# A change to a kernel

A Trainium2 kernel in Tile. Each change is traced through the code before it is run; then its result is given, and at the end why.

## The inputs

From the reference program:

~~~python
D_MODEL = 1024
BATCH = 1
SEQ = 512
DEPTH = 2
HEAD_DIM = 64
GRID_W = 64
N_MEM = 256
A_HEADS = 8
A_WIDTH = A_HEADS * HEAD_DIM
A_GROUPS = ((128, 1), (512, 4), (2048, 16))
BAND_BLOCK = 64
B_HEADS = 8
B_WIDTH = B_HEADS * HEAD_DIM
B_DECAY_LORA = 64
B_ICLR_LORA = 64
B_GN_EPS = 64e-5
B_MIX_COLS = 3 * B_WIDTH + 2 * B_DECAY_LORA + 2 * B_ICLR_LORA
C_HEADS = 8
C_KV_HEADS = 2
C_REP = C_HEADS // C_KV_HEADS
C_WIDTH = C_HEADS * HEAD_DIM
C_KV_WIDTH = C_KV_HEADS * HEAD_DIM
ROPE_THETA = 10000.0
D_HEADS = 4
D_VDIM = 2 * HEAD_DIM
D_QK_WIDTH = D_HEADS * 2 * HEAD_DIM
D_V_WIDTH = D_HEADS * D_VDIM
M_HEADS = 4
M_WIDTH = M_HEADS * HEAD_DIM
NUM_BUCKETS = 32
REL_MAX_DISTANCE = 1024
QBLK = 128
N_BRANCHES = 5
A_SPLIT = (A_WIDTH, A_WIDTH, A_WIDTH, A_WIDTH)
B_SPLIT = (B_WIDTH, B_WIDTH, B_WIDTH, 2 * B_DECAY_LORA, 2 * B_ICLR_LORA, B_WIDTH)
C_SPLIT = (C_WIDTH, C_KV_WIDTH, C_KV_WIDTH, C_WIDTH)
D_SPLIT = (D_QK_WIDTH, D_QK_WIDTH, D_V_WIDTH, D_V_WIDTH)
~~~

The reference program's inputs, by name, type and shape:

~~~text
x: float32 [1, 512, 1024]
mem: float32 [1, 256, 1024]
ln_in_g: float32 [1024]
ln_in_b: float32 [1024]
rel_bias: float32 [32, 12]
w_in: float32 [2, 1024, 8192]
shift_mu: float32 [2, 2, 1792]
rwkv_w0: float32 [2, 2, 512]
rwkv_w_up: float32 [2, 2, 64, 512]
rwkv_a0: float32 [2, 2, 512]
rwkv_a_up: float32 [2, 2, 64, 512]
rwkv_k_k: float32 [2, 512]
rwkv_k_a: float32 [2, 512]
rwkv_r_k: float32 [2, 8, 64]
rwkv_ln_g: float32 [2, 512]
rwkv_ln_b: float32 [2, 512]
c_qnorm_g: float32 [2, 64]
c_knorm_g: float32 [2, 64]
d_lambda: float32 [2, 4, 64]
d_subln_g: float32 [2, 128]
w_mem_kv: float32 [2, 1024, 512]
w_branch: float32 [2, 2304, 1024]
w_gate: float32 [2, 1024, 5120]
b_gate: float32 [2, 5120]
w_out: float32 [2, 1024, 1024]
ln_g: float32 [2, 1024]
ln_b: float32 [2, 1024]
~~~

## The kernel

This version passes the check below.

~~~python
from contextlib import ExitStack
import numpy as np
import concourse.bass as bass
import concourse.tile as tile
from concourse import mybir
from concourse._compat import with_exitstack
F32 = mybir.dt.float32
F32R = mybir.dt.float32r
AF = mybir.ActivationFunctionType
ALU = mybir.AluOpType
PSUM = bass.MemoryType.PSUM
AX = mybir.AxisListType
L = 2
S = 512
OB = 4
EB = 2
HP = 5000
F0 = 4
DM = 1024
ALPHA = (2 * L) ** 0.25
CDEC = float(np.exp(-0.5))
_CW = {}
_off = 0
for _n, _w in (("ident", 128), ("bones", 128), ("ones", 128), ("perm", 128),
               ("mr0", 64), ("mr1", 64), ("mm0", 128), ("mm1", 128), ("mo0", 128), ("mo1", 128),
               ("rst", 512)):
    _CW[_n] = (_off, _w)
    _off += _w
NCST = _off
_PW = {}
_off = 0
for _n, _w in (("bg", 40), ("mu0", 14), ("mu1", 14), ("w0", 8), ("a0", 8), ("kk", 4), ("ka", 4),
               ("rk", 4), ("lng", 4), ("lnb", 4), ("qn", 1), ("kn", 1), ("sub", 1)):
    _PW[_n] = (_off, _w)
    _off += _w
NPAR = _off
@with_exitstack
def encoder_kernel(ctx: ExitStack, tc: tile.TileContext, x, mem, ln_in, rel_bias, w_in, par, w_up, a_up,
                   d_lambda, w_mem, w_branch, w_gate, w_out, lnp, cst, cossin, onehot, cnt, wid, out, dbg=None):
    nc = tc.nc
    dbg = dbg or {}
    const = ctx.enter_context(tc.tile_pool(name="const", bufs=1))
    big = ctx.enter_context(tc.tile_pool(name="big", bufs=1))
    wp = ctx.enter_context(tc.tile_pool(name="wp", bufs=1))
    pp = ctx.enter_context(tc.tile_pool(name="pp", bufs=1, space=PSUM))
    def ps_g():
        return pp.tile([128, 512], F32, name="pg", tag="pg", bufs=2)
    def ps_s():
        return pp.tile([128, 512], F32, name="psc", tag="psc", bufs=2)
    def ps_t():
        return pp.tile([128, 512], F32, name="pt", tag="pt", bufs=2)
    def ps_o():
        return pp.tile([128, 512], F32, name="po", tag="pm", bufs=2)
    def ps_m():
        return pp.tile([128, 512], F32, name="pm", tag="pm", bufs=2)
    mm = nc.tensor.matmul
    act = nc.scalar.activation
    tt = nc.vector.tensor_tensor
    ts = nc.vector.tensor_scalar
    stt = nc.vector.scalar_tensor_tensor
    def f(t):
        return t.bitcast(F32)
    def dump(name, ap, idx=None):
        if name in dbg:
            d = dbg[name] if idx is None else dbg[name][idx]
            nc.sync.dma_start(out=d, in_=ap)
    cs_t = const.tile([128, NCST], F32, name="cst")
    nc.sync.dma_start(out=cs_t, in_=cst)
    def C(n):
        o, w = _CW[n]
        return cs_t[:, o:o + w]
    ident = C("ident")
    eps_t = const.tile([128, 3], F32, name="eps")
    nc.vector.memset(eps_t[:, 0:1], 1e-5)
    nc.vector.memset(eps_t[:, 1:2], 1e-6)
    nc.vector.memset(eps_t[:, 2:3], 64e-5)
    wid_t = const.tile([128, 8, 32], F32, name="wid")
    nc.sync.dma_start(out=wid_t.rearrange("p a b -> p (a b)"), in_=wid)
    EPS5, EPS6, EPSG = eps_t[:, 0:1], eps_t[:, 1:2], eps_t[:, 2:3]
    scr_h = nc.dram_tensor("scr_h", [S, DM], F32, kind="Internal").ap()
    scr_tab = nc.dram_tensor("scr_tab", [12, 1024], F32, kind="Internal").ap()
    scr_toe = nc.dram_tensor("scr_toe", [12, 128, 1024], F32, kind="Internal").ap()
    scr_kv = nc.dram_tensor("scr_kv", [L, 4, 128, 256], F32, kind="Internal").ap()
    scr_o = nc.dram_tensor("scr_o", [18, 128, 2, S], F32, kind="Internal").ap()
    def split_w(src, n):
        raw = wp.tile([128, 1024], F32, name="wraw", tag="wraw", bufs=2)[:, :n]
        nc.sync.dma_start(out=raw, in_=src)
        r = []
        for o in range(0, n, 512):
            w = min(512, n - o)
            hi = wp.tile([128, 512], F32R, name="whi", tag="whi", bufs=4)[:, :w]
            lo = wp.tile([128, 512], F32R, name="wlo", tag="wlo", bufs=4)[:, :w]
            nc.scalar.copy(hi, raw[:, o:o + w])
            tt(lo, raw[:, o:o + w], f(hi), ALU.subtract)
            r.append((hi, lo))
        return r
    def wk(w, k, c=128):
        j, o = divmod(k * c, 512)
        return w[j][0][:, o:o + c], w[j][1][:, o:o + c]
    def gemm3(ps, pairs):
        n = len(pairs)
        for i, (ah, al, bh, bl) in enumerate(pairs):
            mm(ps, ah, bh, start=(i == 0), stop=False)
            mm(ps, ah, bl, start=False, stop=False)
            mm(ps, al, bh, start=False, stop=(i == n - 1))
    def new_hT():
        return big.tile([128, 2, 8, S], F32R, name="hT", tag="hT", bufs=1)
    def proj(ps, l, blk, hT):
        w = split_w(w_in[l, blk], 1024)
        gemm3(ps, [(*wk(w, k), hT[:, 0, k, :], hT[:, 1, k, :]) for k in range(8)])
    def split2(hi, lo, src, scale=None):
        if scale is None:
            nc.scalar.copy(hi, src)
            tt(lo, src, f(hi), ALU.subtract)
        else:
            act(hi, src, AF.Copy, scale=scale)
            stt(lo, src, scale, f(hi), ALU.mult, ALU.subtract)
    def layernorm(pool, xt, t, gb, hT, dst):
        st = pool.tile([128, 2, 6], F32, name="lnst", tag="lnst", bufs=2)
        for i in range(2):
            nc.vector.bn_stats(out=st[:, i, :], in_=xt[:, i * 512:(i + 1) * 512])
        mv = pool.tile([128, 2], F32, name="lnmv", tag="lnmv", bufs=2)
        nc.vector.bn_aggr(out=mv, in_=st)
        rs = pool.tile([128, 2], F32, name="lnrs", tag="lnrs", bufs=2)
        act(rs[:, 0:1], mv[:, 1:2], AF.Ln, bias=EPS5)
        act(rs[:, 0:1], rs[:, 0:1], AF.Exp, scale=-0.5)
        ts(rs[:, 1:2], mv[:, 0:1], rs[:, 0:1], -1.0, ALU.mult, ALU.mult)
        h = pool.tile([128, DM], F32, name="lnh", tag="lnh", bufs=2)
        act(h, xt, AF.Identity, scale=rs[:, 0:1], bias=rs[:, 1:2])
        tt(h, h, gb[:, 0, :], ALU.mult)
        tt(h, h, gb[:, 1, :], ALU.add)
        nc.sync.dma_start(out=dst[t * 128:(t + 1) * 128, :], in_=h)
        if hT is None:
            return
        for j in range(2):
            ps = ps_t()
            for i in range(4):
                nc.tensor.transpose(ps[:, i * 128:(i + 1) * 128], h[:, (4 * j + i) * 128:(4 * j + i + 1) * 128], ident)
            sl = slice(t * 128, (t + 1) * 128)
            pv = ps.rearrange("p (k t) -> p k t", k=4)
            hi = hT[:, 0, 4 * j:4 * j + 4, sl]
            lo = hT[:, 1, 4 * j:4 * j + 4, sl]
            nc.scalar.copy(hi, pv)
            tt(lo, pv, f(hi), ALU.subtract)
    def load_gb(pool, src):
        gb = pool.tile([128, 2, DM], F32, name="lngb", tag="lngb", bufs=1)
        nc.sync.dma_start(out=gb, in_=bass.AP(src.tensor, src.offset, [[0, 128], [DM, 2], [1, DM]]))
        return gb
    hT = new_hT()
    with tc.tile_pool(name="init", bufs=1) as ip:
        gb = load_gb(ip, ln_in)
        for t in range(4):
            xt = ip.tile([128, DM], F32, name="xt", tag="xt", bufs=2)
            nc.sync.dma_start(out=xt, in_=x[t * 128:(t + 1) * 128, :])
            layernorm(ip, xt, t, gb, hT, scr_h)
        rb = ip.tile([32, 12], F32, name="rb", tag="rb")
        nc.sync.dma_start(out=rb, in_=rel_bias)
        oh = ip.tile([32, 1024], F32, name="oh", tag="oh")
        nc.sync.dma_start(out=oh, in_=onehot)
        ct = ip.tile([12, 1024], F32, name="ct", tag="ct")
        nc.sync.dma_start(out=ct, in_=cnt)
        tab = ip.tile([12, 1024], F32, name="tab", tag="tab")
        for i in range(2):
            ps = ps_m()
            sl = slice(i * 512, (i + 1) * 512)
            mm(ps[0:12, :], rb, oh[:, sl], start=True, stop=True)
            stt(tab[:, sl], ps[0:12, :], -1.0, ct[:, sl], ALU.mult, ALU.subtract)
        nc.sync.dma_start(out=scr_tab, in_=tab)
        for h in range(12):
            nc.sync.dma_start(out=scr_toe[h], in_=bass.AP(scr_tab.tensor, h * 1024, [[0, 128], [1, 1024]]))
        mT = ip.tile([128, 2, 8, 256], F32R, name="mT", tag="mT")
        for t in range(2):
            mt = ip.tile([128, DM], F32, name="xt", tag="xt", bufs=2)
            nc.sync.dma_start(out=mt, in_=mem[t * 128:(t + 1) * 128, :])
            for j in range(2):
                ps = ps_t()
                for i in range(4):
                    nc.tensor.transpose(ps[:, i * 128:(i + 1) * 128],
                                        mt[:, (4 * j + i) * 128:(4 * j + i + 1) * 128], ident)
                sl = slice(t * 128, (t + 1) * 128)
                pv = ps.rearrange("p (k t) -> p k t", k=4)
                split2(mT[:, 0, 4 * j:4 * j + 4, sl], mT[:, 1, 4 * j:4 * j + 4, sl], pv)
        for l in range(L):
            for b in range(4):
                w = split_w(w_mem[l, b], 1024)
                ps = ps_g()
                gemm3(ps[:, :256], [(*wk(w, k), mT[:, 0, k, :], mT[:, 1, k, :]) for k in range(8)])
                kv = ip.tile([128, 256], F32, name="kv", tag="kv", bufs=2)
                nc.scalar.copy(kv, ps[:, :256])
                nc.sync.dma_start(out=scr_kv[l, b], in_=kv)
    for l in range(L):
        par_t = const.tile([128, NPAR], F32, name="par", tag="par", bufs=2)
        nc.sync.dma_start(out=par_t, in_=par[l])
        def P(n, i=0, w=1, par_t=par_t):
            o, _ = _PW[n]
            return par_t[:, o + i:o + i + w]
        hb = const.tile([128, 40], F32, name="hb", tag="hb", bufs=2)
        ts(hb, P("bg", 0, 40), 0.5, None, ALU.mult)
        ot = []
        y = [None] * 8
        def new_o():
            return big.tile([128, 2, S], F32R, name="o", tag="o", bufs=OB)
        def finish_o(pool, of, out=False):
            t = pool.tile([128, 2, S], F32R, name="os", tag="os", bufs=2) if out else new_o()
            split2(t[:, 0, :], t[:, 1, :], of)
            return t
        def silu2(pool, l, blk, bufs=2):
            ps = ps_g()
            proj(ps, l, blk, hT)
            g2 = pool.tile([128, S], F32, name="g2", tag="g2", bufs=bufs)
            act(g2, ps, AF.Tanh, scale=0.5)
            stt(g2, g2, 1.0, ps, ALU.add, ALU.mult)
            return g2
        K0 = (0, 4, 8, 12, 16)
        def spill(br, i, t):
            nc.sync.dma_start(out=scr_o[K0[br] + i], in_=f(t))
        def reload(br, n):
            r = []
            for i in range(n):
                t = new_o()
                nc.gpsimd.dma_start(out=t, in_=scr_o[K0[br] + i])
                r.append(t)
            return r
        def branch_steps(br, os, nk):
            k0 = K0[br]
            if os is None:
                os = reload(br, nk)
            for db in range(8):
                ps = ps_g()
                w = split_w(w_gate[l, br * 8 + db], 1024)
                gemm3(ps, [(*wk(w, k), hT[:, 0, k, :], hT[:, 1, k, :]) for k in range(8)])
                gt = wp.tile([128, S], F32, name="gt", tag="gt", bufs=2)
                i = br * 8 + db
                act(gt, ps, AF.Tanh, scale=0.5, bias=hb[:, i:i + 1])
                yield
                ps = ps_g()
                w = split_w(w_branch[l, db, :, k0 * 128:(k0 + nk) * 128], nk * 128)
                gemm3(ps, [(*wk(w, k), os[k][:, 0, :], os[k][:, 1, :]) for k in range(nk)])
                if y[db] is None:
                    y[db] = big.tile([128, S], F32, name="y", tag="y", bufs=8)
                    stt(y[db], gt, 1.0, ps, ALU.add, ALU.mult)
                else:
                    stt(gt, gt, 1.0, ps, ALU.add, ALU.mult)
                    tt(y[db], y[db], gt, ALU.add)
                yield
        def branch(br, os):
            for _ in branch_steps(br, os, len(os)):
                pass
        with tc.tile_pool(name=f"att{l}", bufs=1) as at:
            def tile_of(n, shape, dt, bufs):
                return at.tile(shape, dt, name=n, tag=n, bufs=bufs)
            def qk_parts(src, scale, nm, n=S):
                t = at.tile([128, 2, S], F32R, name=nm, tag=nm, bufs=2)
                split2(t[:, 0, :n], t[:, 1, :n], src, scale)
                return t
            def score(ps, q, k, r0, qb, nk, kr=None):
                kr = r0 if kr is None else kr
                qh = q[r0:r0 + 64, 0, qb * 128:(qb + 1) * 128]
                ql = q[r0:r0 + 64, 1, qb * 128:(qb + 1) * 128]
                kh = k[kr:kr + 64, 0, :nk]
                kl = k[kr:kr + 64, 1, :nk]
                mm(ps[:, :nk], qh, kh, start=True, stop=False)
                mm(ps[:, :nk], ql, kh, start=False, stop=False)
                mm(ps[:, :nk], qh, kl, start=False, stop=True)
            def softmax(ps, nk, bias=None, norm=True):
                st = tile_of("sst", [128, 4], F32, 6)
                p = tile_of("p", [128, S], F32, 5)[:, :nk]
                if bias is not None:
                    nc.vector.tensor_tensor_reduce(out=p, in0=ps[:, :nk], in1=bias, scale=1.0, scalar=3.0e38,
                                                   op0=ALU.add, op1=ALU.min, accum_out=st[:, 0:1])
                    src = p
                else:
                    nc.vector.tensor_reduce(out=st[:, 0:1], in_=ps[:, :nk], axis=AX.X, op=ALU.min)
                    src = ps[:, :nk]
                act(p, src, AF.Exp, scale=-1.0, bias=st[:, 0:1], accum_out=st[:, 1:2])
                nc.vector.reciprocal(st[:, 2:3], st[:, 1:2])
                if norm:
                    ts(p, p, st[:, 2:3], None, ALU.mult)
                return p, st
            def pv(po, ps4, nkb, vwin, first, last):
                for kb in range(nkb):
                    pt = ps_t()
                    for qb in range(4):
                        nc.tensor.transpose(pt[:, qb * 128:(qb + 1) * 128], ps4[qb][:, kb * 128:(kb + 1) * 128], ident)
                    pT = tile_of("pT", [128, 2, S], F32R, 2)
                    split2(pT[:, 0, :], pT[:, 1, :], pt)
                    vh, vl = vwin(kb)
                    s0 = first and kb == 0
                    s1 = last and kb == nkb - 1
                    mm(po, vh, pT[:, 0, :], start=s0, stop=False)
                    mm(po, vh, pT[:, 1, :], start=False, stop=False)
                    mm(po, vl, pT[:, 0, :], start=False, stop=s1)
            def v_tok(vT, nkb):
                pt = ps_t()
                for kb in range(nkb):
                    nc.tensor.transpose(pt[:, kb * 128:(kb + 1) * 128], vT[:, kb * 128:(kb + 1) * 128], ident)
                return pt.rearrange("p (k c) -> p k c", c=128)[:, :nkb]
            def v_pair(pv3, nkb):
                v = tile_of("v", [128, 2, 4, 192], F32R, 2)
                for i in range(2):
                    nc.gpsimd.memset(f(v[:, i, :, 64:128]), 0.0)
                def halves(a):
                    return a[:, :, 0:64], a[:, :, 128:192]
                for c in range(2):
                    sl = slice(c * 128, c * 128 + 64)
                    src = pv3[:, :, c * 64:c * 64 + 64]
                    split2(v[:, 0, :nkb, sl], v[:, 1, :nkb, sl], src)
                return v
            def out_gate(po, g2, out=False):
                of = tile_of("of", [128, S], F32, 2)
                stt(of, po, 0.5, g2, ALU.mult, ALU.mult)
                return finish_o(at, of, out)
            def load_bias(h):
                b = tile_of("bias", [128, 896], F32, 2)
                nc.sync.dma_start(out=b, in_=bass.AP(scr_toe.tensor, h * 131072 + 127, [[1023, 128], [1, 896]]))
                return b
            oA = []
            for hp in range(4):
                ps = ps_g()
                proj(ps, l, hp, hT)
                q = qk_parts(ps, -0.125, "q")
                ps = ps_g()
                proj(ps, l, 4 + hp, hT)
                k = qk_parts(ps, None, "k")
                ps = ps_g()
                proj(ps, l, 8 + hp, hT)
                vT = tile_of("vT", [128, S], F32, 1)
                nc.scalar.copy(vT, ps)
                v = v_pair(v_tok(vT, 4), 4)
                po = ps_o()
                for i in range(2):
                    b = load_bias(2 * hp + i)
                    p4 = []
                    for qb in range(4):
                        ps = ps_s()
                        score(ps, q, k, 64 * i, qb, S)
                        p, _ = softmax(ps, S, b[:, 384 - 128 * qb:896 - 128 * qb])
                        p4.append(p)
                    pv(po, p4, 4, lambda kb: (v[:, 0, kb, 64 * i:64 * i + 128], v[:, 1, kb, 64 * i:64 * i + 128]),
                       i == 0, i == 1)
                g2 = silu2(at, l, 12 + hp)
                oA.append(out_gate(po, g2))
                dump("oA%d" % l, f(oA[-1][:, 0, :]), hp)
            branch(0, oA)
            cos_t = tile_of("cos", [128, 2, S], F32, 1)
            nc.sync.dma_start(out=cos_t, in_=cossin)
            def rotated(blk, gain):
                ps = ps_g()
                proj(ps, l, blk, hT)
                t = tile_of("qf", [128, S], F32, 2)
                nc.scalar.copy(t, ps)
                sq = tile_of("of", [128, S], F32, 2)
                act(sq, ps, AF.Square)
                ss = ps_m()
                mm(ss, C("bones"), sq, start=True, stop=True)
                act(sq, ss, AF.Ln, scale=1.0 / 64, bias=EPS6)
                act(sq, sq, AF.Exp, scale=-0.5)
                stt(t, t, gain, sq, ALU.mult, ALU.mult)
                rot = ps_m()
                mm(rot, C("perm"), t, start=True, stop=True)
                r = tile_of("of", [128, S], F32, 2)
                tt(r, rot, cos_t[:, 1, :], ALU.mult)
                tt(t, t, cos_t[:, 0, :], ALU.mult)
                tt(t, t, r, ALU.add)
                return t
            kf = rotated(38, P("kn"))
            kd = []
            for g in range(2):
                t = tile_of("k", [128, 2, S], F32R, 2)
                own, oth = slice(64 * g, 64 * g + 64), slice(64 - 64 * g, 128 - 64 * g)
                src = kf[own, :]
                nc.scalar.copy(t[own, 0, :], src)
                nc.scalar.copy(t[oth, 0, :], src)
                tt(t[own, 1, :], src, f(t[own, 0, :]), ALU.subtract)
                tt(t[oth, 1, :], src, f(t[own, 0, :]), ALU.subtract)
                kd.append(t)
            ps = ps_g()
            proj(ps, l, 39, hT)
            vT = tile_of("vT", [128, S], F32, 1)
            nc.scalar.copy(vT, ps)
            v3 = v_tok(vT, 4)
            vc = []
            for c in range(2):
                t = tile_of("v", [128, 2, 4, 192], F32R, 2)
                nc.gpsimd.memset(f(t[:, :, :, 0:64]), 0.0)
                nc.gpsimd.memset(f(t[:, :, :, 128:192]), 0.0)
                split2(t[:, 0, :, 64:128], t[:, 1, :, 64:128], v3[:, :, c * 64:c * 64 + 64])
                vc.append(t)
            for b in range(4):
                q = qk_parts(rotated(34 + b, P("qn")), -0.125, "q")
                g = b // 2
                po = ps_o()
                for i in range(2):
                    p4 = []
                    for qb in range(4):
                        ps = ps_s()
                        score(ps, q, kd[g], 64 * i, qb, S)
                        p, _ = softmax(ps, S)
                        p4.append(p)
                    o0 = 64 - 64 * i
                    pv(po, p4, 4, lambda kb: (vc[g][:, 0, kb, o0:o0 + 128], vc[g][:, 1, kb, o0:o0 + 128]), i == 0, i == 1)
                g2 = silu2(at, l, 40 + b)
                t = out_gate(po, g2, True)
                spill(2, b, t)
                dump("oC%d" % l, f(t[:, 0, :]), b)
            with tc.tile_pool(name=f"attd{l}", bufs=1) as ad:
                lt = ad.tile([128, 4, 64], F32, name="lt", tag="lt")
                nc.sync.dma_start(out=lt, in_=bass.AP(d_lambda.tensor, d_lambda[l].offset, [[0, 128], [64, 4], [1, 64]]))
                lam = ad.tile([128, 4], F32, name="lam", tag="lam")
                lp = ad.tile([128, 2, 64], F32, name="lp", tag="lp")
                tt(lp, lt[:, 0::2, :], lt[:, 1::2, :], ALU.mult)
                nc.vector.tensor_reduce(out=lam[:, 0:2], in_=lp, axis=AX.X, op=ALU.add)
                act(lam[:, 0:2], lam[:, 0:2], AF.Exp)
                lam_init = 0.8 - 0.6 * float(np.exp(-0.3 * l))
                tt(lam[:, 2:3], lam[:, 1:2], lam[:, 0:1], ALU.subtract)
                ts(lam[:, 2:3], lam[:, 2:3], -lam_init, None, ALU.add)
                ts(lam[:, 3:4], P("sub"), 0.5 * (1.0 - lam_init), None, ALU.mult)
                for h in range(4):
                    ps = ps_g()
                    proj(ps, l, 44 + h, hT)
                    q = qk_parts(ps, -0.125, "q")
                    ps = ps_g()
                    proj(ps, l, 48 + h, hT)
                    k = qk_parts(ps, None, "k")
                    ps = ps_g()
                    proj(ps, l, 52 + h, hT)
                    vT = tile_of("vT", [128, S], F32, 1)
                    nc.scalar.copy(vT, ps)
                    v3 = v_tok(vT, 4)
                    v = tile_of("v", [128, 2, 4, 192], F32R, 2)
                    split2(v[:, 0, :, 0:128], v[:, 1, :, 0:128], v3)
                    b = load_bias(8 + h)
                    p4 = []
                    for qb in range(4):
                        bs = b[:, 384 - 128 * qb:896 - 128 * qb]
                        ps = ps_s()
                        score(ps, q, k, 0, qb, S)
                        p0, _ = softmax(ps, S, bs)
                        ps = ps_s()
                        score(ps, q, k, 64, qb, S)
                        p1, st = softmax(ps, S, bs, norm=False)
                        tt(st[:, 3:4], st[:, 2:3], lam[:, 2:3], ALU.mult)
                        stt(p0, p1, st[:, 3:4], p0, ALU.mult, ALU.add)
                        p4.append(p0)
                    po = ps_o()
                    pv(po, p4, 4, lambda kb: (v[:, 0, kb, 0:128], v[:, 1, kb, 0:128]), True, True)
                    o = ad.tile([128, S], F32, name="oraw", tag="oraw", bufs=2)
                    nc.scalar.copy(o, po)
                    sq = tile_of("of", [128, S], F32, 2)
                    act(sq, po, AF.Square)
                    ssd = ps_m()
                    mm(ssd, C("ones"), sq, start=True, stop=True)
                    act(sq, ssd, AF.Ln, scale=1.0 / 128, bias=EPS5)
                    act(sq, sq, AF.Exp, scale=-0.5)
                    stt(o, o, lam[:, 3:4], sq, ALU.mult, ALU.mult)
                    g2 = silu2(at, l, 56 + h)
                    tt(o, o, g2, ALU.mult)
                    t = finish_o(at, o, True)
                    spill(3, h, t)
                    dump("oD%d" % l, f(t[:, 0, :]), h)
            with tc.tile_pool(name=f"attm{l}", bufs=1) as am:
                kv = am.tile([128, 4, 256], F32, name="kvm", tag="kvm")
                nc.sync.dma_start(out=kv, in_=scr_kv[l].rearrange("b p t -> p b t"))
                for b in range(2):
                    ps = ps_g()
                    proj(ps, l, 60 + b, hT)
                    q = qk_parts(ps, -0.125, "q")
                    k = qk_parts(kv[:, b, :], None, "k", 256)
                    v = v_pair(v_tok(kv[:, 2 + b, :], 2), 2)
                    po = ps_o()
                    for i in range(2):
                        p4 = []
                        for qb in range(4):
                            ps = ps_s()
                            score(ps, q, k, 64 * i, qb, 256)
                            p, _ = softmax(ps, 256)
                            p4.append(p)
                        pv(po, p4, 2, lambda kb: (v[:, 0, kb, 64 * i:64 * i + 128], v[:, 1, kb, 64 * i:64 * i + 128]),
                           i == 0, i == 1)
                    g2 = silu2(at, l, 62 + b)
                    t = out_gate(po, g2, True)
                    spill(4, b, t)
                    dump("oM%d" % l, f(t[:, 0, :]), b)
        oB = []
        with tc.tile_pool(name=f"rw{l}", bufs=1) as rp:
            def recurrence():
                def T(n, shape, bufs=1, dt=F32):
                    return rp.tile(shape, dt, name=n, tag=n, bufs=bufs)
                def tmp(n="tmp"):
                    return rp.tile([128, S], F32, name=n, tag="tmp", bufs=6)
                cf = T("cf", [128, 46])
                tt(cf[:, 0:14], P("mu0", 0, 14), P("mu1", 0, 14), ALU.add)
                ts(cf[:, 0:14], cf[:, 0:14], -1.0, 1.0, ALU.mult, ALU.add)
                ts(cf[:, 14:22], P("w0", 0, 8), 0.5, None, ALU.mult)
                ts(cf[:, 22:30], P("a0", 0, 8), 0.5, None, ALU.mult)
                ts(cf[:, 30:34], P("kk", 0, 4), -1.0, None, ALU.mult)
                ts(cf[:, 34:38], P("ka", 0, 4), -0.5, 1.0, ALU.mult, ALU.add)
                ts(cf[:, 38:42], P("ka", 0, 4), 0.5, None, ALU.mult)
                ts(cf[:, 42:46], P("lng", 0, 4), 1.0, None, ALU.mult)
                def mixed(blk, dst):
                    ps = ps_g()
                    proj(ps, l, 16 + blk, hT)
                    act(dst, ps, AF.Copy, scale=cf[:, blk:blk + 1])
                    stt(dst[:, 1:], ps[:, :S - 1], P("mu0", blk), dst[:, 1:], ALU.mult, ALU.add)
                    stt(dst[:, :S - 1], ps[:, 1:], P("mu1", blk), dst[:, :S - 1], ALU.mult, ALU.add)
                wd = T("wd", [128, S])
                mixed(12, wd)
                act(wd, wd, AF.Tanh)
                ad_ = T("ad", [128, S])
                mixed(13, ad_)
                ones_bd = C("bones")
                def project(p, res):
                    up = T("up", [128, 2, 128], 1)
                    nc.sync.dma_start(out=up[:, 0, :], in_=w_up[l, :, p * 128:(p + 1) * 128])
                    nc.sync.dma_start(out=up[:, 1, :], in_=a_up[l, :, p * 128:(p + 1) * 128])
                    res.append(up)
                    for nm, b in (("k", 4), ("r", 0), ("v", 8)):
                        t = T(nm, [128, S], 1)
                        mixed(b + p, t)
                        res.append(t)
                        yield
                def pair_start(p):
                    res = []
                    yield from project(p, res)
                    up, k, r, v = res
                    sq = tmp()
                    act(sq, k, AF.Square, scale=P("kk", p))
                    ps = ps_s()
                    mm(ps, ones_bd, sq, start=True, stop=True)
                    rn = tmp()
                    ts(rn, ps, 1e-24, None, ALU.max)
                    act(rn, rn, AF.Ln)
                    act(rn, rn, AF.Exp, scale=-0.5)
                    nkk = T("nkk", [128, S], 1)
                    stt(nkk, k, cf[:, 30 + p:31 + p], rn, ALU.mult, ALU.mult)
                    vs = tmp()
                    vv = v.rearrange("p (c u t) -> p c u t", u=2, t=64)
                    vsv = vs.rearrange("p (c u t) -> p c u t", u=2, t=64)
                    for u in range(2):
                        nc.gpsimd.tensor_copy(vsv[:, :, u, :], vv[:, :, 1 - u, :])
                    pt = ps_s()
                    for c in range(4):
                        nc.tensor.transpose(pt[:, c * 128:(c + 1) * 128], vs[:, c * 128:(c + 1) * 128], ident)
                    vsw = T("vsw", [128, 4, 128], 2)
                    nc.scalar.copy(vsw, pt.rearrange("p (c x) -> p c x", x=128))
                    kes = T("kes", [128, S], 1)
                    pairs[p] = dict(up=up, k=k, r=r, v=v, nkk=nkk, vsw=vsw, kes=kes, sy=[])
                def early(p, e):
                    if e == 0:
                        yield from pair_start(p)
                    q = pairs[p]
                    up, k, r, v, nkk, vsw, kes = (q[n] for n in ("up", "k", "r", "v", "nkk", "vsw", "kes"))
                    i = e * 4 + p
                    ps = ps_s()
                    mm(ps, up[64 * e:64 * e + 64, 0, :], wd[64 * e:64 * e + 64, :], start=True, stop=True)
                    s2 = tmp()
                    act(s2, ps, AF.Tanh, scale=0.5, bias=cf[:, 14 + i:15 + i])
                    ts(s2, s2, 1.0, None, ALU.add)
                    ps = ps_s()
                    mm(ps, up[64 * e:64 * e + 64, 1, :], ad_[64 * e:64 * e + 64, :], start=True, stop=True)
                    ai = tmp()
                    act(ai, ps, AF.Tanh, scale=0.5, bias=cf[:, 22 + i:23 + i])
                    hc = 0.5 * CDEC
                    csum = tmp()
                    nc.vector.tensor_tensor_scan(csum, C("rst"), s2, 0.0, ALU.mult, ALU.add)
                    tot = csum.rearrange("p (c t) -> p c t", t=64)[:, :, 63:64]
                    gc = T("gc", [128, 8], 2)
                    act(gc, tot.rearrange("p c o -> p (c o)"), AF.Exp, scale=-hc)
                    bef = tmp()
                    tt(bef, csum, s2, ALU.subtract)
                    aft = tmp()
                    tt(aft.rearrange("p (c t) -> p c t", t=64), tot.to_broadcast([128, 8, 64]),
                       csum.rearrange("p (c t) -> p c t", t=64), ALU.subtract)
                    if e == 0:
                        incl, excl, comp = csum, bef, aft
                    else:
                        tt(s2, aft, s2, ALU.add)
                        incl, excl, comp = s2, aft, bef
                    ke = tmp()
                    ts(ke, ai, cf[:, 38 + p:39 + p], cf[:, 34 + p:35 + p], ALU.mult, ALU.add)
                    tt(ke, ke, k, ALU.mult)
                    ts(ai, ai, -0.5, -0.5, ALU.mult, ALU.add)
                    tt(ai, ai, nkk, ALU.mult)
                    if e == 0:
                        nc.vector.tensor_copy(kes, ke)
                    else:
                        tt(kes, kes, ke, ALU.add)
                        rbd = T("rbd", [128, 128], 1)
                        ts(rbd, ones_bd, P("rk", p), None, ALU.mult)
                        tt(kes, kes, r, ALU.mult)
                        ps = ps_s()
                        mm(ps, rbd, kes, start=True, stop=True)
                        bo = T("bo", [128, S], 1)
                        tt(bo, ps, v, ALU.mult)
                    yield
                    BK = T("BK", [128, 4, 2, 2, 64], 1)
                    A0 = T("AR", [128, 8, 2, 64], EB)
                    def cu(t):
                        return t.rearrange("p (c u t) -> p c u t", u=2, t=64)
                    gx = tmp()
                    act(gx, incl, AF.Exp, scale=hc)
                    bv = BK.rearrange("p c u s t -> p c (u s) t")
                    tt(bv[:, :, 0::3, :], cu(ai), cu(gx), ALU.mult)
                    tt(bv[:, :, 1:3, :], cu(ke), cu(gx), ALU.mult)
                    A = excl
                    act(A, excl, AF.Exp, scale=-hc)
                    tt(A, nkk, A, ALU.mult)
                    act(comp, comp, AF.Exp, scale=-hc)
                    B2, K2 = ai, gx
                    tt(B2, ai, comp, ALU.mult)
                    for u in range(2):
                        tt(cu(K2)[:, :, u, :], cu(ke)[:, :, 1 - u, :], cu(comp)[:, :, 1 - u, :], ALU.mult)
                    gx = incl
                    act(gx, incl, AF.Exp, scale=-hc)
                    for h in range(2):
                        sl = slice(64 * h, 64 * h + 64)
                        tt(A0[sl, :, 1 - h, :], gx[sl].rearrange("p (c t) -> p c t", t=64),
                           r[sl].rearrange("p (c t) -> p c t", t=64), ALU.mult)
                        idb = ident[sl, 64 * h:64 * h + 64].rearrange("p (o t) -> p o t", o=1).to_broadcast([64, 8, 64])
                        gcb = gc[sl].rearrange("p (c o) -> p c o", o=1).to_broadcast([64, 8, 64])
                        tt(A0[sl, :, h, :], idb, gcb, ALU.mult)
                    yield
                    Z = T("Z", [128, 2, 4, 128], EB)
                    OM = T("OM", [128, 2, 8, 128], EB)
                    pt = ps_s()
                    for c in range(4):
                        nc.tensor.transpose(pt[:, c * 128:(c + 1) * 128], A[:, c * 128:(c + 1) * 128], ident)
                    nc.scalar.copy(Z[:, :, :, 0:64], pt.rearrange("p (c h j) -> p h c j", h=2, j=64))
                    for src, sw in ((B2, 0), (K2, 1)):
                        pt = ps_s()
                        for c in range(4):
                            nc.tensor.transpose(pt[:, c * 128:(c + 1) * 128], src[:, c * 128:(c + 1) * 128], ident)
                        for u in range(2):
                            rw = slice(64 * (u ^ sw), 64 * (u ^ sw) + 64)
                            for h in range(2):
                                dst = OM[rw, h].rearrange("p (c u) x -> p c u x", u=2)[:, :, u, 64 * h:64 * h + 64]
                                nc.scalar.copy(dst, pt.rearrange("p (c h j) -> p c h j", h=2, j=64)[rw, :, h, :])
                    yield
                    NO = T("NO", [128, 2, 4, 128], EB)
                    NS = T("NS", [128, 8, 32], 1)
                    for h in range(2):
                        pmv = ps_s()
                        sl = slice(64 * h, 64 * h + 64)
                        for c2 in range(2):
                            ps = ps_s()
                            pv4 = ps.rearrange("p (j x t) -> p j x t", x=2, t=64)
                            for j in range(4):
                                c = 4 * c2 + j
                                kb_ = BK[sl, c // 2, c % 2].rearrange("p s t -> p (s t)")
                                mm(ps[:, j * 128:j * 128 + 64], kb_, A0[sl, c, 1 - h, :], start=True, stop=True)
                                mm(ps[:, j * 128 + 64:(j + 1) * 128], kb_, A[sl, c * 64:(c + 1) * 64], start=True, stop=True)
                            mr = C("mr%d" % e).rearrange("p (o t) -> p o t", o=1).to_broadcast([128, 4, 64])
                            mmk = C("mm%d" % e).rearrange("p (o u t) -> p o u t", o=1, u=2).to_broadcast([128, 2, 2, 64])
                            mok = C("mo%d" % e).rearrange("p (o u t) -> p o u t", o=1, u=2).to_broadcast([128, 2, 2, 64])
                            toff = 64 * (1 - h)
                            tt(OM[:, h, 4 * c2:4 * c2 + 4, toff:toff + 64], pv4[:, :, 0, :], mr, ALU.mult)
                            pn = ps.rearrange("p (c u x t) -> p c u x t", c=2, u=2, t=64)[:, :, :, 1, :]
                            MB = T("MB", [128, 2, 128], 2)
                            tt(MB.rearrange("p c (u t) -> p c u t", u=2), pn, mmk, ALU.mult)
                            tt(NO[:, h, 2 * c2:2 * c2 + 2, :].rearrange("p c (u t) -> p c u t", u=2), pn, mok, ALU.mult)
                            for g in range(4):
                                rw = slice(32 * g, 32 * g + 32)
                                o = 32 * (g % 2)
                                nc.scalar.copy(NS[rw, 4 * h + 2 * c2:4 * h + 2 * c2 + 2, :], pn[rw, :, g // 2, o:o + 32])
                            for c in range(2):
                                j = 2 * c2 + c
                                mm(pmv[:, j * 64:(j + 1) * 64], MB[:, c, :], vsw[:, j, 64 * h:64 * h + 64],
                                   start=True, stop=True)
                        yield
                        nc.scalar.copy(Z[:, h, :, 64:128], pmv[:, 0:256].rearrange("p (c j) -> p c j", j=64))
                    U = T("uw", [128, 32, 32], 1)
                    nc.vector.transpose(out=U, in_=bass.AP(NS.tensor, NS.offset, [list(NS.ap[0]), [1, 32], [32, 8], [0, 4]]))
                    W = T("W", [128, 8, 32], 1)
                    nc.gpsimd.tensor_copy(W, wid_t)
                    for s in range(31, 0, -1) if e == 0 else range(31):
                        if e == 0:
                            t8, rsl, n = slice(s // 4, 8), slice(0, s), s
                        else:
                            t8, rsl, n = slice(0, s // 4 + 1), slice(s + 1, 32), 31 - s
                        nt = t8.stop - t8.start
                        pr = T("pr", [128, 80], 1)[:, :nt * n].rearrange("p (a b) -> p a b", b=n)
                        tt(pr, W[:, t8, s:s + 1].to_broadcast([128, nt, n]),
                           U[:, s:s + 1, rsl].to_broadcast([128, nt, n]), ALU.mult)
                        tt(W[:, t8, rsl], W[:, t8, rsl], pr, ALU.add)
                        if s % 8 == 4:
                            yield
                    WD = T("uw", [128, 8, 128], 1)
                    nc.gpsimd.memset(WD, 0.0)
                    for g in range(4):
                        gs = slice(32 * g, 32 * g + 32)
                        nc.vector.transpose(out=WD[gs, :, gs].rearrange("p k (a b) -> p a k b", b=4), in_=W[gs])
                    yield
                    q[e] = (WD, Z, NO, OM, A0)
                    if e == 1:
                        q["bo"] = bo
                def late(p, e):
                    q = pairs[p]
                    WD, Z, NO, OM, A0 = q[e]
                    vsw = q["vsw"]
                    SY = T("SY", [128, 8, 2, 64], 2)
                    prev = None
                    for c2 in (0, 1) if e == 0 else (1, 0):
                        WA = T("WA", [128, 2, 2, 64], 1)
                        UV = T("UV", [128, 2, 2, 2, 64], 1)
                        for u in range(2):
                            rw = slice(64 * (1 - u), 64 * (1 - u) + 64)
                            nc.gpsimd.tensor_copy(UV[rw, :, :, u, :],
                                                  vsw[rw, 2 * c2:2 * c2 + 2].rearrange("p c (h j) -> p h c j", h=2))
                        px, pa, pb = ps_t(), ps_t(), ps_m()
                        packs = [(h, c, 2 * h + c) for h in range(2) for c in range(2)]
                        for h, c, j in packs:
                            mm(px[:, j * 128:(j + 1) * 128], WD[:, 4 * h + 2 * c2 + c, :], Z[:, h, 2 * c2 + c, :],
                               start=True, stop=True)
                        x1 = T("x1", [128, 4, 128], 1)
                        nc.scalar.copy(x1, px.rearrange("p (c x) -> p c x", x=128))
                        for h, c, j in packs:
                            mm(pa[:, j * 128:(j + 1) * 128], NO[:, h, 2 * c2 + c, :], x1[:, j, :], start=True, stop=True)
                        x2 = T("x2", [128, 4, 128], 1)
                        nc.scalar.copy(x2, pa.rearrange("p (c x) -> p c x", x=128))
                        for h, c, j in packs:
                            mm(pb[:, j * 128:(j + 1) * 128], WD[:, 4 * h + 2 * c2 + c, :], x2[:, j, :], start=True, stop=True)
                        pb4 = pb.rearrange("p (h c x) -> p h c x", h=2, x=128)
                        x14 = x1.rearrange("p (h c) x -> p h c x", h=2)
                        tt(WA, pb4[:, :, :, 0:64], x14[:, :, :, 0:64], ALU.add)
                        for u in range(2):
                            rw = slice(64 * u, 64 * u + 64)
                            tt(UV[rw, :, :, u, :], pb4[rw, :, :, 64:128], x14[rw, :, :, 64:128], ALU.add)
                        yield
                        PE_ = T("PE", [128, 4, 128], 1)
                        QY = T("QY", [128, 4, 2, 64], 1)
                        for u in range(2):
                            ps = ps_t()
                            rw = slice(64 * u, 64 * u + 64)
                            for c in range(2):
                                for h in range(2):
                                    mm(ps[64 * h:64 * h + 64, c * 128:(c + 1) * 128], WA[rw, h, c, :],
                                       OM[rw, h, 4 * c2 + 2 * c + u, :], start=True, stop=True)
                            tt(PE_[:, u::2].rearrange("p c (x t) -> p c x t", x=2),
                               ps[:, 0:256].rearrange("p (c x t) -> p c x t", c=2, x=2),
                               A0[:, 4 * c2 + u:4 * c2 + 4:2], ALU.add)
                        ps = ps_m()
                        for j in range(4):
                            c = 4 * c2 + j
                            for h in range(2):
                                jj = 2 * j + h
                                mm(ps[:, jj * 64:(jj + 1) * 64], OM[:, h, c, :], UV[:, h, j // 2, c % 2, :],
                                   start=True, stop=True)
                        nc.scalar.copy(QY, ps.rearrange("p (c h j) -> p c h j", c=4, h=2))
                        yield
                        for j in range(4) if e == 0 else range(3, -1, -1):
                            c = 4 * c2 + j
                            if prev is None:
                                nc.scalar.copy(SY[:, c], QY[:, j])
                            else:
                                for h in range(2):
                                    ps = ps_t() if h == 0 else ps_m()
                                    mm(ps[:, 0:64], PE_[64 * h:64 * h + 64, j, :],
                                       SY[64 * h:64 * h + 64, prev, h, :], start=True, stop=True)
                                    tt(SY[:, c, h], ps[:, 0:64], QY[:, j, h], ALU.add)
                            prev = c
                            yield
                    q["sy"].append(SY)
                    if e == 0:
                        return
                    sy, bo = q["sy"], q["bo"]
                    yield
                    tt(sy[0], sy[0], sy[1], ALU.add)
                    po = ps_o()
                    for c in range(8):
                        for h in range(2):
                            rw = slice(64 * (1 - h), 64 * (1 - h) + 64)
                            mm(po[64 * h:64 * h + 64, c * 64:(c + 1) * 64], sy[0][rw, c, h, :], ident[rw, rw], start=True, stop=True)
                    ys = tmp()
                    nc.scalar.copy(ys, po)
                    ps = ps_m()
                    mm(ps, ones_bd, ys, start=True, stop=True)
                    stt(ys, ps, -1.0 / 64, ys, ALU.mult, ALU.add)
                    sq = tmp()
                    act(sq, ys, AF.Square)
                    ps = ps_m()
                    mm(ps, ones_bd, sq, start=True, stop=True)
                    act(sq, ps, AF.Ln, scale=1.0 / 64, bias=EPSG)
                    act(sq, sq, AF.Exp, scale=-0.5)
                    tt(ys, ys, sq, ALU.mult)
                    ts(ys, ys, P("lng", p), P("lnb", p), ALU.mult, ALU.add)
                    tt(ys, ys, bo, ALU.add)
                    g2 = silu2(rp, l, 16 + 14 + p, 1)
                    stt(ys, ys, 0.5, g2, ALU.mult, ALU.mult)
                    dump("oB%d" % l, ys, p)
                    oB.append(finish_o(rp, ys))
                pairs = {}
                units = [(p, e) for p in range(4) for e in range(2)]
                yield from early(*units[0])
                for n, u in enumerate(units):
                    a, b = late(*u), early(*units[n + 1]) if n + 1 < len(units) else iter(())
                    live = [a, b]
                    while live:
                        for g in list(live):
                            if next(g, 0) == 0:
                                live.remove(g)
                            else:
                                yield
            def fill():
                for br, nk in ((2, 4), (3, 4), (4, 2)):
                    yield from branch_steps(br, None, nk)
            fl = fill()
            rec = recurrence()
            i = 0
            while True:
                with tc.high_priority(offset=HP):
                    if next(rec, 0) == 0:
                        break
                if i >= F0:
                    next(fl, None)
                i += 1
            for _ in fl:
                pass
        branch(1, oB)
        with tc.tile_pool(name=f"out{l}", bufs=1) as op:
            yh = []
            for db in range(8):
                t = op.tile([128, 2, S], F32R, name="yh", tag="yh", bufs=8)
                split2(t[:, 0, :], t[:, 1, :], y[db], 0.5)
                yh.append(t)
            gb = load_gb(op, lnp[l])
            z = [op.tile([128, DM], F32, name="z", tag="z", bufs=4) for _ in range(4)]
            for t in range(4):
                nc.sync.dma_start(out=z[t], in_=scr_h[t * 128:(t + 1) * 128, :])
            last = l == L - 1
            if not last:
                hT = new_hT()
            for n in range(4):
                ws = split_w(w_out[l, n, :, 0:1024], 1024) + split_w(w_out[l, n, :, 1024:2048], 1024)
                for t in range(4):
                    ps = ps_g()
                    sl = slice(t * 128, (t + 1) * 128)
                    pairs = []
                    for k in range(8):
                        pairs.append((yh[k][:, 0, sl], yh[k][:, 1, sl], *wk(ws, k, 256)))
                    gemm3(ps[:, :256], pairs)
                    zs = z[t][:, n * 256:(n + 1) * 256]
                    stt(zs, zs, ALPHA, ps[:, :256], ALU.mult, ALU.add)
                    if n == 3:
                        layernorm(op, z[t], t, gb, None if last else hT, out if last else scr_h)
def _bucket(rel):
    nb, me = 16, 8
    n = np.abs(rel)
    nf = np.maximum(n, 1).astype(np.float32)
    large = me + (np.log(nf / me) / np.log(1024 / me) * (nb - me)).astype(np.int32)
    large = np.minimum(large, nb - 1)
    return np.where(rel > 0, nb, 0) + np.where(n < me, n, large)
def _constants():
    c = np.zeros((128, NCST), np.float32)
    def put(n, a):
        o, w = _CW[n]
        c[:a.shape[0], o:o + w] = a
    p = np.arange(128)
    put("ident", np.eye(128))
    put("bones", (p[:, None] // 64 == p[None, :] // 64).astype(np.float32))
    put("ones", np.ones((128, 128)))
    perm = np.zeros((128, 128))
    for m in range(128):
        if m % 32 < 16:
            perm[m + 16, m] = -1.0
        else:
            perm[m - 16, m] = 1.0
    put("perm", perm)
    s, t = np.arange(64)[:, None], np.arange(64)[None, :]
    for e in range(2):
        strict = (s < t) if e == 0 else (s > t)
        incl = (s <= t) if e == 0 else (s >= t)
        off = strict & (s // 32 != t // 32)
        put("mr%d" % e, np.concatenate([incl, incl], 0).astype(np.float32))
        mk = np.zeros((128, 2, 64))
        mk[64:, 0] = strict
        mk[:64, 1] = strict
        put("mm%d" % e, mk.reshape(128, 128))
        mo = np.zeros((128, 2, 64))
        mo[:64, 0] = off
        mo[64:, 1] = off
        put("mo%d" % e, mo.reshape(128, 128))
    r = np.ones((128, 8, 64))
    r[:, :, 0] = 0
    put("rst", r.reshape(128, 512))
    pos = np.arange(S)
    freqs = (np.float32(10000.0) ** (-(np.arange(16, dtype=np.float32) / np.float32(16)))).astype(np.float32)
    cs = np.zeros((128, 2, S), np.float32)
    for ch in range(128):
        d = ch % 64
        ps = (pos // 64 if d < 32 else pos % 64).astype(np.float32)
        ang = (ps * freqs[d % 16]).astype(np.float32)
        cs[ch, 0] = np.cos(ang)
        cs[ch, 1] = np.sin(ang)
    rel = np.arange(1024) - 511
    oh = (np.arange(32)[:, None] == _bucket(rel)[None, :]).astype(np.float32)
    n = np.abs(rel)
    count = (n <= 64).astype(int) + ((n <= 256) & (n % 4 == 0)) + (n % 16 == 0)
    cn = np.zeros((12, 1024), np.float32)
    cn[:8] = np.where(count > 0, np.log(np.maximum(count, 1)), -1e30)
    wid = np.zeros((4, 8, 4, 8, 32), np.float32)
    for q in range(4):
        for a in range(8):
            wid[:, :, q, a, 4 * a + q] = 1
    return c, cs, oh, cn, wid.reshape(128, 256)
def _layout(a):
    n = {k: np.asarray(v) for k, v in a.items()}
    z = {}
    z["x"] = n["x"][0]
    z["mem"] = n["mem"][0]
    z["ln_in"] = np.stack([n["ln_in_g"], n["ln_in_b"]])
    z["rel_bias"] = n["rel_bias"]
    def blocks(w):
        l, d, c = w.shape
        return w.reshape(l, d // 128, 128, c // 128, 128).transpose(0, 3, 2, 1, 4).reshape(l, c // 128, 128, d)
    z["w_in"] = blocks(n["w_in"])
    def cols(v):
        return v.reshape(L, -1, 128).transpose(0, 2, 1)
    def two(v):
        return np.concatenate([v, v], 1)[:, :, None]
    z["par"] = np.concatenate([
        cols(n["b_gate"]), cols(n["shift_mu"][:, 0]), cols(n["shift_mu"][:, 1]), cols(n["rwkv_w0"]), cols(n["rwkv_a0"]),
        cols(n["rwkv_k_k"]), cols(n["rwkv_k_a"]), cols(n["rwkv_r_k"]), cols(n["rwkv_ln_g"]), cols(n["rwkv_ln_b"]),
        two(n["c_qnorm_g"]), two(n["c_knorm_g"]), cols(n["d_subln_g"])], 2)
    z["w_up"] = n["rwkv_w_up"].reshape(L, 128, 512)
    z["a_up"] = n["rwkv_a_up"].reshape(L, 128, 512)
    z["d_lambda"] = n["d_lambda"]
    z["w_mem"] = blocks(n["w_mem_kv"])
    order = list(range(0, 512)) + list(range(512, 1024)) + list(range(1024, 1536)) + list(range(1536, 2304))
    z["w_branch"] = blocks(n["w_branch"])
    z["w_gate"] = blocks(n["w_gate"])
    w = n["w_out"].reshape(L, 8, 128, 4, 256).transpose(0, 3, 2, 1, 4)
    z["w_out"] = w.reshape(L, 4, 128, 2048)
    z["lnp"] = np.stack([n["ln_g"], n["ln_b"]], 1)
    z["cst"], z["cossin"], z["onehot"], z["cnt"], z["wid"] = _constants()
    return {k: np.ascontiguousarray(v) for k, v in z.items()}
_INS = ["x", "mem", "ln_in", "rel_bias", "w_in", "par", "w_up", "a_up", "d_lambda", "w_mem", "w_branch", "w_gate",
        "w_out", "lnp", "cst", "cossin", "onehot", "cnt", "wid"]
def kernel(**inputs):
    import concourse.bacc as bacc
    from concourse.bass_utils import run_bass_kernel_spmd as run
    z = _layout(inputs)
    nc = bacc.Bacc("TRN2", target_bir_lowering=False, num_devices=1)
    arrays, args = {}, {}
    for name in _INS:
        arrays[f"in_{name}_dram"] = z[name]
        args[name] = nc.dram_tensor(f"in_{name}_dram", z[name].shape, F32, kind="ExternalInput").ap()
    o = nc.dram_tensor("out_0_dram", (S, DM), F32, kind="ExternalOutput").ap()
    with tile.TileContext(nc) as tc:
        encoder_kernel(tc, *[args[k] for k in _INS], o)
    r = run(nc, [arrays], core_ids=[0])
    return r.results[0]["out_0_dram"].reshape(1, S, DM)
~~~

## The check

Each version is built for the chip and then run in the instruction-level simulator with its race detector on. The run must end, and the outputs must be finite and agree with the reference within bounds. A version can fail by a data race, a semaphore race, a deadlock, NaN or inf, wrong values, a read of memory that it has not written, or a refusal by the build. The simulator fills memory that was never written with NaN and refuses most reads of bytes that still belong to an earlier tile. Tile gives a tile its slot at its first write; tiles of one tag take their slots in the order in which the code first writes them, while other ready work may be reordered; a deadlock over slots is found when the kernel is built. The race detector takes semaphore waits and drains, with what follows from them, as order. Queue order serves between TensorE's matmuls and transposes, except in the row-tile case below; on another engine it does not order a compute instruction's write after an earlier compute instruction's read, whatever the distance. It also counts as data races, when nothing orders them, two engines on one PSUM bank and 32-partition quadrant, reads included; two matmuls from different row tiles of one tiling mode into one bank and quadrant; and two Pool instructions in which different Q7 cores both read or both write the same 16 partitions, the cores being counted from each operand's start partition. A wait on an engine's compute instruction covers its earlier compute instructions. Most reads of SBUF or PSUM bytes last written under another tensor's name are refused, padding included.

## Change 1, to the kernel above

~~~diff
--- before.py
+++ after.py
@@ -16,6 +16,8 @@
 EB = 2
 HP = 5000
 F0 = 4
+FR = 0.27
+NQ = 48
 DM = 1024
 ALPHA = (2 * L) ** 0.25
 CDEC = float(np.exp(-0.5))
@@ -805,14 +807,16 @@
                     yield from branch_steps(br, None, nk)
             fl = fill()
             rec = recurrence()
-            i = 0
+            i = nf = 0
             while True:
                 with tc.high_priority(offset=HP):
                     if next(rec, 0) == 0:
                         break
-                if i >= F0:
+                i += 1
+                while nf < min(NQ, (i - F0) * FR):
                     next(fl, None)
-                i += 1
+                    nf += 1
+            print("steps", i, "filled", nf)
             for _ in fl:
                 pass
         branch(1, oB)
~~~

### Trace

1. The hunks.
 - Hunk 1 adds the Python constants `FR = 0.27` and `NQ = 48`; no buffer is touched.
 - Hunk 2 replaces `if i >= F0: next(fl, None)` by `while nf < min(NQ, (i - F0) * FR)`, with `i += 1` moved ahead of it, and adds a `print`. It alters where the steps of `fill()` are traced among the steps of `recurrence()`. Tags touched through reordering: `pg`, `wraw`, `whi`, `wlo`, `gt`, `o`, `y`. No shape or index changes.

2. Names. Does `nf`, `FR` or `NQ` collide with a kernel name? Inside `encoder_kernel`, `f` is a function and `nf` appears only in `_bucket`, as a local there. `i` was already used in this loop; closures such as `lambda kb: ... 64 * i` were consumed inside their own loops. `fl` and `rec` are unchanged. `t`, `b` and `n` are not rebound. No collision.

3. Loop by hand. At i = 1..4, (i − 4)·0.27 ≤ 0, so nothing is filled. At i = 5, 0.27 > 0: one step, nf = 1. At i = 8, 1.08 > 1: nf = 2. At i = 12, 2.16: nf = 3. The bound stops at 48, and `next(fl, None)` on an exhausted generator would return None while `nf` still rises, so the loop ends. Each branch yields 8·2 = 16 steps, three branches 48: NQ matches. Any remainder is drained by `for _ in fl: pass`.

4. How many recurrence steps exist? `early(p,0)`: 3 from `project`, then after kes, after A0, after OM, 2 in the h loop, s in 28, 20, 12, 4 for 4, one after WD: 13. `early(p,1)`: 10. `late(p,0)`: per c2 1+1+4, twice, 12; `late(p,1)`: 13. The total is 4·(13+10+12+13) = 192. The merged loop yields once per generator step, so about 192. Then (192 − 4)·0.27 = 50.76, so 48 is reached near i = 182, within the recurrence. Formerly all 48 had been traced by about i = 52.

5. Slots of tag `o`, OB = 4. In trace order, `reload(2,4)` takes 4 slots, `reload(3,4)` waits on branch 2's last use, `reload(4,2)` on branch 3's. `oB` also takes `new_o()` in `finish_o(rp, ys)` when `late(p,1)` ends. Does interleaving now create a cycle? The ends of pairs 0 to 3 fall near i = 61, 109, 157 and 191: start-up 13; units (0,0) 12+10 = 22 to 35; (0,1) 13+13 = 26 to 61; (1,0) 83; (1,1) 109; (2,0) 131; (2,1) 157; (3,0) 169+10 = 179; (3,1) 192.

6. Branch boundaries in the new order. Step nf = 1 starts branch 2 at i = 5. Step 17 starts when 0.27(i−4) > 16: i = 64. Step 33 starts when 0.27(i−4) > 32: i = 123. So the first-write order of tag `o` is: four C reloads (i = 5), oB0 (i ≈ 61), four D reloads (i = 64), oB1 (≈ 109), two M reloads (i = 123), oB2 (≈ 157), oB3 (≈ 191).

7. Follow that with four slots. C0–C3 fill all. oB0 needs a C tile's release, which comes after the last C step, number 16, at (i−4)·0.27 > 15, i = 60. That is traced before oB0 at about 61. oB0 takes one slot and lives until `branch(1, oB)`, after the loop. Then `reload(3,4)` needs four D tiles, with oB0 holding one slot: only three remain. D3's `dma_start` needs a slot which only C tiles (three), D0–D2 or oB0 could give. D0–D2 are read in every one of the 16 steps of branch 3, each `gemm3` over k = 0..3 including `os[3]`; their last uses come after D3 is read. oB0 is read only in `branch(1, oB)`.

8. Could tile order escape this? First writes of one tag follow code order, so oB0 precedes D0–D3 whenever `finish_o` is traced before i = 64. The high priority cannot move D3 earlier. Even were the count off by a few so that D came first, oB1 or oB0 would wait on D's release, and then the M reloads need two: check oB0 after D, oB1 before M, giving 2+2 = 4, which fits. The verdict therefore rests on oB0 before or after D.

9. Recheck the count. The inner `while live` loop yields for each successful `next`; a finishing generator does not yield. `late` here: `yield` after UV, after QY, 4 per c2 → 12; e = 1 adds one before `tt(sy[0]...)` → 13. The `finish_o` of pair 0 runs when `late(0,1)` resumes after its 13th yield. `late` is served first each round, and `early(1,0)` also has 13. Cumulative is 13+12+10 = 35, plus 26 = 61; on the next round `late` runs to its end. The 62nd `next(rec, 0)`, made with i = 61, traces oB0. For D, i = 63 gives 15.93 (no) and i = 64 gives 16.2 (the 17th step, which enters `reload(3,4)`). oB0 comes first by two steps.

10. Is the wait a true cycle? D3 waits for a slot; oB0's release waits for its last reader in `branch(1, oB)`. Those matmuls write `pg` tiles, first written in order after branch 3's `pg` tiles, whose gemms read D3. The `tt(y[db], y[db], gt, ALU.add)` of branch 1 also follows branch 3's update of the same `y[db]`. So D3 → branch 3 → branch 1 → oB0's release → D3. Before the change, D and M were entered at about steps 20 and 36, before any oB, so oB tiles only waited on finished branches.

11. Remaining places: `pg`, `whi` and `wlo` are used whole within one step, so their interleaving closes. `wraw` likewise. `spill`/`reload` data in `scr_o` is written before `rw` opens. No new operand or engine appears.

12. Forecast: the shared four-slot tag `o` gives oB0 a slot before the four D reloads, which then cannot all be live. The order is fixed by first-write order, so the cycle is met on every schedule, when the kernel is built, before any value could be compared.

Verdict before the run: it deadlocks (chance of passing: 4 in 100).

### Result

The version deadlocked.

~~~text
DeadlockException: Deadlock detected!
Tile up_9231 (needed by I-9232, InstDMACopy from kernel.py::516) is waiting for a slot of tag 'up' (without tag= or offset=, a tile's tag is its name) of pool 'rw0' (bufs=1); all of that tag's slots are held by up_7835.
Tile rbd_10036 (needed by I-10037, InstTensorScalarPtr from kernel.py::591) is waiting for a slot of tag 'rbd' (without tag= or offset=, a tile's tag is its name) of pool 'rw0' (bufs=1); all of that tag's slots are held by rbd_8680.
Tile o_7311 (needed by I-7312, InstDMACopy from kernel.py::223) is waiting for a slot of tag 'o' (without tag= or offset=, a tile's tag is its name) of pool 'big' (bufs=4); all of that tag's slots are held by o_7220, o_7305, o_7307, o_7309.
Tile whi_7784 (needed by I-7786, InstTensorCopy from kernel.py::95) is waiting for a slot of tag 'whi' (without tag= or offset=, a tile's tag is its name) of pool 'wp' (bufs=4); all of that tag's slots are held by whi_7397, whi_7624, whi_7723, whi_7727.
Tile wraw_7902 (needed by I-7903, InstDMACopy from kernel.py::89) is waiting for a slot of tag 'wraw' (without tag= or offset=, a tile's tag is its name) of pool 'wp' (bufs=2); all of that tag's slots are held by wraw_7782, wraw_7840.
Tile pg_7720 (needed by I-7731, InstMatmult from kernel.py::105) is waiting for a slot of tag 'pg' (without tag= or offset=, a tile's tag is its name) of pool 'pp' (bufs=2); all of that tag's slots are held by pg_7394, pg_7621.
Tile W_8936 (needed by I-8937, InstTensorCopy from kernel.py::676) is waiting for a slot of tag 'W' (without tag= or offset=, a tile's tag is its name) of pool 'rw0' (bufs=1); all of that tag's slots are held by W_8341.
If the tiles on a line above must be live at the same time, raise bufs= for their tag or give some of them another tag.
  line 952, in kernel: with tile.TileContext(nc) as tc:
~~~

## Trying a fix

Steps 7 and 10 already found this fault. The message's third line shows it: o_7311 is D3, waiting at the reload's DMA, while o_7305, o_7307 and o_7309 are D0 to D2 and o_7220 is oB0, which is kept until `branch(1, oB)`.

~~~diff
--- before.py
+++ after.py
@@ -790,5 +790,5 @@
                     stt(ys, ys, 0.5, g2, ALU.mult, ALU.mult)
                     dump("oB%d" % l, ys, p)
-                    oB.append(finish_o(rp, ys))
+                    nc.sync.dma_start(out=scr_o[K0[1] + p, :, 0, :], in_=ys)
                 pairs = {}
                 units = [(p, e) for p in range(4) for e in range(2)]
@@ -820,4 +820,8 @@
             for _ in fl:
                 pass
+        for p in range(4):
+            yt = wp.tile([128, S], F32, name="gt", tag="gt", bufs=2)
+            nc.sync.dma_start(out=yt, in_=scr_o[K0[1] + p, :, 0, :])
+            oB.append(finish_o(wp, yt))
         branch(1, oB)
         with tc.tile_pool(name=f"out{l}", bufs=1) as op:
~~~

No `oB` tile holds tag `o` during the loop, so C, D and M reloads each follow finished readers. The paced fill stays. Rows 4 to 7 of `scr_o` were unused; the float32 values are split only after reload, with the same arithmetic. Existing `gt` slots carry them, so SBUF size is unchanged. Across fill yields only `gt`, `os` and `y` live. The remaining risk is a dependency through DRAM or another fault hidden by the first. Chance of passing: 88 in 100.

The patched version passed the check.

The run confirms that the paced build now completes and that the outputs agree with the reference; the patched version was not run on a chip. The patch cures the fault and keeps `FR`, `NQ` and the pacing. It gives up splitting each pair's result inside the recurrence: a round trip through `scr_o` is added, and all four splits follow the loop.

## Why change 1 failed

The rule: a tile keeps its slot until its last access, read or write, has finished, and Tile hands out a tag's slots in first-write order. Tiles kept until after the loop therefore reduce what is left for any group that must be live together and is first written later. Before the change the same lines were safe: the D and M reloads were traced at i = 20 and 36, before any oB tile.

On a chip. The build stops while the instructions are being ordered, so no program exists and nothing reaches a chip.

The trace in hindsight. Steps 7 and 9 decided it: oB0 is first written before D0, and recounting gives 13, 35, 61 and the 62nd call, against i = 64 for the 17th fill step.

Two steps hold false words. Step 4, "48 is reached near i = 182": `nf` becomes 48 once (i − 4)·0.27 exceeds 47, at i = 179 (47.25). Step 7, "D0–D2 are read in every one of the 16 steps of branch 3": only the 8 w_branch steps read `os`; the 8 gate steps read `hT`. Neither touches the cycle.

Step 8's alternative, with D first, was not run. The patched version leaves i = 64 as it is and takes the oB tiles out of the loop's contest for slots.

To carry over. When a change moves the tracing of one producer of tiles against another sharing the tag, list the tag's first writes in the new trace order and check that tiles whose last reader is traced after a later group leave enough slots for that group, where its tiles must be live together.
